# A change to a kernel

A Trainium2 kernel in Tile for eight cores. Each change is traced through the code before it is run; then its result is given, and at the end why.

## The inputs

From the reference program:

~~~python
D_MODEL = 1024
BATCH = 1
SEQ = 1024
DEPTH = 1
N_META = 16
Q_BLOCK = 128
ATT_HEADS = 8
ATT_KV_HEADS = 2
HEAD_DIM = 64
ATT_W = ATT_HEADS * HEAD_DIM
KV_W = ATT_KV_HEADS * HEAD_DIM
IDX_HEADS = 8
IDX_DIM = 64
TOPK_MAX = 256
ROPE_THETA = 10000.0
CONV_W = D_MODEL // 2
CONV_K = 3
D_FF = 256 * ((8 * D_MODEL // 3 + 255) // 256)
LN_EPS = 1e-5
DEEPNORM_ALPHA = (2.0 * DEPTH) ** 0.25
DEEPNORM_BETA = (8.0 * DEPTH) ** -0.25
PROJ_WIDTHS = (ATT_W, KV_W, KV_W, IDX_HEADS * IDX_DIM, IDX_DIM, IDX_HEADS,
               CONV_W, CONV_W, CONV_W, D_MODEL, D_MODEL)
PROJ_W = sum(PROJ_WIDTHS)
kernel_name = "hybrid_dsa_shortconv_macaron_deepnorm"
_drawn_inputs = setup_float32
def setup_float32(seed: int = 0) -> dict:
    key = jax.random.key(0)
    ks = jax.random.split(key, 20)
    f32 = jnp.float32
    def nrm(k, shape, fan_in, scale=1.0):
        return jax.random.normal(k, shape, f32) * (scale * fan_in ** -0.5)
    def gain(k):
        return 1.0 + 0.02 * jax.random.normal(k, (DEPTH, D_MODEL), f32)
    def bias(k):
        return 0.02 * jax.random.normal(k, (DEPTH, D_MODEL), f32)
    beta = DEEPNORM_BETA
    return {
        "x": jax.random.normal(ks[0], (BATCH, SEQ, D_MODEL), f32),
        "meta_tokens": jax.random.normal(ks[1], (N_META, D_MODEL), f32),
        "ffn1_w_gate": nrm(ks[2], (DEPTH, D_MODEL, D_FF), D_MODEL),
        "ffn1_w_up": nrm(ks[3], (DEPTH, D_MODEL, D_FF), D_MODEL),
        "ffn1_w_down": nrm(ks[4], (DEPTH, D_FF, D_MODEL), D_FF, beta),
        "ln1_g": gain(ks[5]),
        "ln1_b": bias(ks[6]),
        "w_in": nrm(ks[7], (DEPTH, D_MODEL, PROJ_W), D_MODEL),
        "conv_w": nrm(ks[8], (DEPTH, CONV_K, CONV_W), CONV_K),
        "w_att_out": nrm(ks[9], (DEPTH, ATT_W, D_MODEL), ATT_W, beta),
        "w_conv_out": nrm(ks[10], (DEPTH, CONV_W, D_MODEL), CONV_W, beta),
        "w_o": nrm(ks[11], (DEPTH, D_MODEL, D_MODEL), D_MODEL, beta),
        "ln2_g": gain(ks[12]),
        "ln2_b": bias(ks[13]),
        "ffn2_w_gate": nrm(ks[14], (DEPTH, D_MODEL, D_FF), D_MODEL),
        "ffn2_w_up": nrm(ks[15], (DEPTH, D_MODEL, D_FF), D_MODEL),
        "ffn2_w_down": nrm(ks[16], (DEPTH, D_FF, D_MODEL), D_FF, beta),
        "ln3_g": gain(ks[17]),
        "ln3_b": bias(ks[18]),
    }
def setup_float32(seed=0):
    import zlib
    import numpy as np
    out = dict(_drawn_inputs(seed))
    spreads = {}
    factors = {'meta_tokens': 6.29,
     'w_att_out': 2.788,
     'ln2_g': 2.864,
     'ln2_b': 2.72,
     'ln3_g': 2.875,
     'ln3_b': 2.903}
    for name, (base, spread) in spreads.items():
        noise = np.random.default_rng([zlib.crc32(name.encode()), seed]).standard_normal(out[name].shape)
        drawn = base * np.exp(spread * noise) if base else spread * noise
        out[name] = __import__('jax').numpy.asarray(drawn.astype(out[name].dtype))
    for name, factor in factors.items():
        out[name] = (out[name] * factor).astype(out[name].dtype)
    return out
def setup_inputs():
    return {k: jnp.asarray(v).astype(jnp.bfloat16) for k, v in setup_float32(0).items()}
~~~

## The kernel

This version passes the check below. Parts that the changes do not touch are left out, as marked.

~~~python
import ml_dtypes
import numpy as np
import concourse.bass as bass
import concourse.tile as tile
from concourse import mybir, dve_ops
from concourse.replica_groups import get_cc_xor_peer_info
A = mybir.AluOpType
AF = mybir.ActivationFunctionType
F32 = mybir.dt.float32
BF16 = mybir.dt.bfloat16
I32 = mybir.dt.int32
X = mybir.AxisListType.X
NM = 16
ALPHA = 2.0 ** 0.25
EPS = 1e-5
FFH = 1408
NEG = -1.0e30
TOPK = 256
CW = 64 + 64 + 4
EXT = 20
EOWN = 18
def input_shard_spec():
    return {
        "ffn1_w_gate": (None, None, "hbm"),
        "ffn1_w_up": (None, None, "hbm"),
        "ffn1_w_down": (None, "hbm", None),
    }
# ... lines 28 to 46 left out
def kernel(tc, ins, outs):
    with tc.manual_schedule(engines={mybir.EngineType.PE, mybir.EngineType.Activation, mybir.EngineType.DVE, mybir.EngineType.SP, mybir.EngineType.Pool}):
        _kernel(tc, ins, outs)
def _kernel(tc, ins, outs):
# ... lines 51 to 60 left out
    V, S, P, T = nc.vector, nc.scalar, nc.gpsimd, nc.tensor
    with (
        tc.sbuf_pool(name="wp", bufs=9) as wp,
        tc.sbuf_pool(name="cp", bufs=1) as cp,
        tc.sbuf_pool(name="ap", bufs=1) as ap,
        tc.sbuf_pool(name="ap2", bufs=2) as ap2,
        tc.psum_pool(name="ps", bufs=1) as ps,
    ):
        def big():
            return ps.tile([128, 2, 512], F32, name="b2", tag="b2", bufs=3)
        def small(dt=F32):
            return ps.tile([128, 512 if dt == F32 else 1024], dt, name="b1", tag="b1", bufs=2)
        def warm(n, where=None):
            t = small()[:] if where is None else where()[:, 0, :]
            for _ in range(n):
                T.matmul(t, wz[:, 0:128], wz[:], start=True, stop=True)
        def wslot():
            return wp.tile([128, 4096], BF16, name="w", tag="w")
        wz = cp.tile([128, 512], BF16, name="wz")
        V.memset(wz[:], 0.0)
        warm(7)
        x_own = ap.tile([128, 1024], BF16, name="x_own")
        x_oth = ap.tile([128, 1024], BF16, name="x_oth", tag="scr0")
        x_ext = ap.tile([EXT, 1024], BF16, name="x_ext")
        ident_f = ap.tile([128, 128], F32, name="ident_f")
# ... lines 86 to 95 left out
        def hold(t, trig):
            if trig is not None:
                trig[0](t[0:1, 0:1], trig[1])
        def load_gu(wg, wu, c0, n, trig=None):
            t = wslot()
            hold(t, trig)
            v = t[:, 0:16 * n].rearrange("p (h k f) -> p h k f", h=2, k=8)
            nc.sync.dma_start(out=v[:, 0], in_=wg.rearrange("(k p) f -> p k f", p=128)[:, :, c0:c0 + n])
            nc.sync.dma_start(out=v[:, 1], in_=wu.rearrange("(k p) f -> p k f", p=128)[:, :, c0:c0 + n])
            return v
        def load_rows(w, r0, nr, trig=None):
            t = wslot()
            hold(t, trig)
            v = t[:, 0:nr * 1024].rearrange("p (k f) -> p k f", k=nr)
            nc.sync.dma_start(out=v, in_=w[r0 * 128:(r0 + nr) * 128, :].rearrange("(k p) f -> p k f", p=128))
            return v
        def load_win(c0, n, trig=None):
            t = wslot()
            hold(t, trig)
            v = t[:, 0:8 * n].rearrange("p (k f) -> p k f", k=8)
            nc.sync.dma_start(out=v, in_=w_in[:, :, c0:c0 + n])
            return v
        g1, u1, d1 = ins["ffn1_w_gate"][0], ins["ffn1_w_up"][0], ins["ffn1_w_down"][0]
        f1_gu = [(load_gu(g1, u1, 256 * i, min(256, FFH - 256 * i)), min(256, FFH - 256 * i)) for i in range(6)]
        f1_d = [load_rows(d1, 0, 4), load_rows(d1, 4, 4), load_rows(d1, 8, 3)]
        craw = cp.tile([44, 128], BF16, name="craw")
# ... lines 122 to 124 left out
        percore = cp.tile([128, CW], F32, name="percore")
        nc.sync.dma_start(out=percore[:], in_=percore_d[bass.ds(pid * 128, 128), :])
        metat = cp.tile([16, 128], F32, name="metat")
# ... lines 128 to 131 left out
        w_kv = cp.tile([128, 8, 256], BF16, name="w_kv")
        nc.sync.dma_start(out=w_kv[:], in_=w_in[:, :, 512:768])
        w_ki = cp.tile([128, 8, 72], BF16, name="w_ki")
        nc.sync.dma_start(out=w_ki[:], in_=w_in[:, :, 1280:1352])
        def load_row(name, key):
            t = cp.tile([128, 1024], BF16, name=name, tag=name[0], bufs=2)
            nc.sync.dma_start(out=t[:], in_=ins[key][0:1, :].to_broadcast([128, 1024]))
            return t
        ident = cp.tile([128, 128], BF16, name="ident")
        V.tensor_copy(ident[:], ident_f[:])
        eps4 = cp.tile([128, 1], F32, name="eps4")
        V.memset(eps4[:], 4.0 * EPS)
        dum = cp.tile([128, 1], F32, name="dum")
        S.activation(dum[:], eps4[:], AF.Silu)
        ident4 = cp.tile([128, 4, 128], BF16, name="ident4")
        P.tensor_copy(ident4[:], ident[:].unsqueeze(1).to_broadcast([128, 4, 128]))
        onescol = cp.tile([128, 65], BF16, name="onescol")
        P.memset(onescol[:, 0:64], 0.0)
        P.memset(onescol[:, 64:65], 1.0)
        onesbf = cp.tile([128, 128], BF16, name="onesbf")
        P.memset(onesbf[:], 1.0 / 1024.0)
        pair_rcv = ap.tile([128, 2, 512], BF16, name="pair_rcv")
        pair_rcx = ap.tile([128, 8 * EOWN], BF16, name="pair_rcx")
        kiT = ap.tile([65, 1040], BF16, name="kiT")
        kT = [ap.tile([65, 1040], BF16, name=f"kT{g}") for g in range(2)]
        vall = ap.tile([128, 8, 130], BF16, name="vall")
        P.memset(kT[0][64:65, :], 1.0)
        P.memset(kiT[64:65, :], 0.0)
        qiT = ap.tile([65, 8, 128], BF16, name="qiT")
        P.memset(qiT[64:65, :, :], 0.0)
        P.memset(kT[1][64:65, :], 1.0)
        pair_snd = ap.tile([128, 2, 512], BF16, name="pair_snd", tag="xs")
        pair_snx = ap.tile([128, 8 * EOWN], BF16, name="pair_snx")
        vmsg = ap.tile([128, 2, 65], BF16, name="vmsg")
        P.memset(vmsg[:, :, 64:65], 1.0)
        vmeta = ap.tile([16, 2, 65], BF16, name="vmeta")
        P.memset(vmeta[:, :, 64:65], 1.0)
        ws = ap.tile([128, 32], F32, name="ws")
        for i in range(16):
            P.memset(ws[:, i:i + 1], 2.0 ** -i)
        iota8 = ap.tile([128, 9], F32, name="iota8")
# ... lines 173 to 176 left out
        with tc.collective(replica_groups=groups, shared_outs=shared, sems=7) as cc:
            xT = ap.tile([128, 8, 276], BF16, name="xT", tag="xT")
# ... lines 179 to 189 left out
            hT = ap.tile([128, 11, 276], BF16, name="hT", tag="pt")
            ft = 0
            for (w, n) in f1_gu:
                for j in range(n // 128):
# ... lines 194 to 197 left out
                    sg = ap2.tile([128, 512], BF16, name="sg")
# ... lines 199 to 202 left out
            def wd1(f):
                return f1_d[f // 4][:, f % 4, :]
            def pair_send(dst, src, sem):
                for arm in tc.SwitchCoreId([mybir.EngineType.Pool], n=128):
                    peer = get_cc_xor_peer_info(arm.logical % 128, 1, node_id_4=arm.node_id_4)
                    cc.remote_dma(dst, src, remote_sem=cc.sems[sem], pid=peer.peer_pid, routing_id=peer.peer_routing_id, dma_engine_mask=peer.peer_dma_mask)
                    n = bin(peer.peer_dma_mask).count("1")
                cc.wait_inc(cc.sems[sem], n, acquire=[dst])
# ... lines 211 to 228 left out
            pext = ap.tile([128, 8, EOWN], F32, name="pext")
# ... lines 230 to 232 left out
            ccol = cp.tile([128, 44], F32, name="ccol")
            S.copy(ccol[:], pcc[:, 0:44])
            g1c, b1c, g2c, b2c, cw = (ccol[:, 0:8], ccol[:, 8:16], ccol[:, 16:24], ccol[:, 24:32], ccol[:, 32:44])
            def ln_half(y, st, res, coef, src, h):
                sl = slice(h * 512, (h + 1) * 512)
                V.scalar_tensor_tensor(y[:, sl], res[:, sl], coef, src, op0=A.mult, op1=A.add)
                V.bn_stats(st[:, h, :], y[:, sl])
            def ln_finish(st, tagp):
                mv = ap.tile([128, 2], F32, name=tagp + "mv")
                V.bn_aggr(mv[:], st[:].rearrange("p a b -> p (a b)"))
                sd = ap.tile([128, 1], F32, name=tagp + "sd")
                S.activation(sd[:], mv[:, 1:2], AF.Sqrt, bias=eps4[:])
                rstd = ap.tile([128, 1], F32, name=tagp + "rs")
                V.reciprocal(rstd[:], sd[:])
                return mv[:, 0:1], rstd[:]
            def normalise_T(y, mu, rstd, dst, xn, gc, bc):
                for q4 in range(2):
                    sl = slice(q4 * 512, (q4 + 1) * 512)
                    V.tensor_scalar(xn[:, sl], y[:, sl], mu, rstd, op0=A.subtract, op1=A.mult)
                for q4 in range(2):
# ... lines 253 to 256 left out
                    for j in range(4):
                        d = q4 * 4 + j
                        if q4:
                            V.tensor_scalar(dst(d), tp[:, j * 128:(j + 1) * 128], gc[:, d:d + 1], bc[:, d:d + 1], op0=A.mult, op1=A.add)
                        else:
                            S.activation(dst(d), tp[:, j * 128:(j + 1) * 128], AF.Identity, scale=gc[:, d:d + 1], bias=bc[:, d:d + 1])
            y1 = ap.tile([128, 1024], F32, name="y1", tag="f4b")
            st1 = ap.tile([128, 2, 6], F32, name="st1")
# ... lines 265 to 271 left out
            cpen = ap.tile([128, 1024], BF16, name="cpen", tag="cpen")
# ... lines 273 to 275 left out
            h1T = ap.tile([128, 8, EOWN + 128], BF16, name="h1T")
            ye = ap.tile([128, 8, EOWN], F32, name="ye")
            rcx = pair_rcx[:].rearrange("p (d e) -> p d e", d=8)
            P.tensor_scalar(ye[:], xT[:, :, 2:20], 2.0 * ALPHA, None, op0=A.mult)
            P.tensor_tensor(ye[:], ye[:], pext[:], op=A.add)
            P.tensor_tensor(ye[:], ye[:], rcx, op=A.add)
            yeb = ap.tile([128, 8, 2, EOWN], BF16, name="yeb")
            P.tensor_copy(yeb[:, :, 0, :], ye[:])
# ... lines 284 to 287 left out
            cwd = ap.tile([128, 12, 128], BF16, name="cwd")
            P.tensor_tensor(cwd[:], ident[:].unsqueeze(1).to_broadcast([128, 12, 128]), cw.unsqueeze(2).to_broadcast([128, 12, 128]), op=A.mult)
            stx = ap.tile([128, 2 * EOWN], F32, name="stx")
            S.copy(stx[:], pst[:, 0:2 * EOWN])
            mean_e = stx[:, 0:EOWN]
            var_e = ap.tile([128, EOWN], F32, name="var_e")
            P.tensor_tensor(var_e[:], mean_e, mean_e, op=A.mult)
            P.tensor_tensor(var_e[:], stx[:, EOWN:2 * EOWN], var_e[:], op=A.subtract)
            P.tensor_scalar(var_e[:], var_e[:], 0.0, None, op0=A.max)
            sd_e = ap.tile([128, EOWN], F32, name="sd_e")
            S.activation(sd_e[:], var_e[:], AF.Sqrt, bias=eps4[:])
            rstd_e = ap.tile([128, EOWN], F32, name="rstd_e")
# ... lines 300 to 302 left out
            xn1 = ap.tile([128, 1024], BF16, name="xn1", tag="xn")
            normalise_T(y1, mu, rstd, lambda d: h1T[:, d, EOWN:EOWN + 128], xn1, g1c, b1c)
            V.reciprocal(rstd_e[:], sd_e[:])
            bc3 = [128, 8, EOWN]
            P.tensor_tensor(ye[:], ye[:], mean_e.unsqueeze(1).to_broadcast(bc3), op=A.subtract)
            P.tensor_tensor(ye[:], ye[:], rstd_e[:].unsqueeze(1).to_broadcast(bc3), op=A.mult)
            P.tensor_tensor(ye[:], ye[:], g1c.unsqueeze(2).to_broadcast(bc3), op=A.mult)
            P.tensor_tensor(h1T[:, :, 0:EOWN], ye[:], b1c.unsqueeze(2).to_broadcast(bc3), op=A.add)
            def own(k):
                return h1T[:, k, EOWN:EOWN + 128]
            def gate_mm(pg, w2, q4, js):
                for j in js:
                    for k in range(8):
                        T.matmul(pg[:, j * 128:(j + 1) * 128], w2[q4][:, k, j * 128:(j + 1) * 128], own(k), start=(k == 0), stop=(k == 7))
            def gate_tanh(pg, th, q4):
                S.activation(th[:, q4 * 4:q4 * 4 + 4, :], pg[:].rearrange("p (a b) -> p a b", a=4), AF.Tanh, scale=0.5)
            def gate_half(w2, th, q4):
                pg = small()
                gate_mm(pg, w2, q4, range(4))
                gate_tanh(pg, th, q4)
            pk = big()
            pq = big()
            def proj_k(k):
                T.matmul(pk[:, 0, 0:128], own(k), w_kv[:, k, 0:128], start=(k == 0), stop=False)
                T.matmul(pk[:, 0, 128:200], own(k), w_ki[:, k, :], start=False, stop=(k == 7))
                T.matmul(pk[:, 1, 0:128], own(k), w_kv[:, k, 128:256], start=(k == 0), stop=(k == 7))
            def proj_qi(k):
                T.matmul(pq[:, 0, :], own(k), w_qi[:, k, :], start=(k == 0), stop=(k == 7))
# ... lines 331 to 334 left out
            def rope(E, dst, src, nh, n, C, Sn, nm):
                s3 = src.rearrange("p (h d) -> p h d", h=nh)
                t1 = ap2.tile([128, 4, 64], F32, name=nm + "1", tag="rt1")
                E.tensor_tensor(t1[0:n, 0:nh, :], s3, C.unsqueeze(1).to_broadcast([n, nh, 64]), op=A.mult)
                t2 = ap2.tile([128, 4, 64], F32, name=nm + "2", tag="rt2")
                E.tensor_tensor(t2[0:n, 0:nh, 0:32], s3[:, :, 32:64], Sn[:, 0:32].unsqueeze(1).to_broadcast([n, nh, 32]), op=A.mult)
                E.tensor_tensor(t2[0:n, 0:nh, 32:64], s3[:, :, 0:32], Sn[:, 32:64].unsqueeze(1).to_broadcast([n, nh, 32]), op=A.mult)
                E.tensor_tensor(dst, t1[0:n, 0:nh, :], t2[0:n, 0:nh, :], op=A.add)
            kr = ap.tile([128, 3, 64], BF16, name="kr")
            rope(V, kr[:], pk[:, 0, 0:192], 3, 128, rC, rS, "rt")
            S.copy(vmsg[:, :, 0:64], pk[:, 1, 0:128].rearrange("p (g d) -> p g d", g=2))
            wi = ap.tile([128, 8], BF16, name="wi")
            S.activation(wi[:], pk[:, 0, 192:200], AF.Copy, scale=float(512.0 ** -0.5))
            kmsg = ap.tile([64, 3, 128], BF16, name="kmsg")
            for k in range(4, 8):
                proj_qi(k)
            thv = ap.tile([128, 8, 128], BF16, name="thv", tag="thv")
# ... lines 352 to 358 left out
            def r8(t):
                return t.rearrange("p (r c) -> p r c", r=8)
# ... lines 361 to 368 left out
            diag = ap.tile([128, 8, 128], BF16, name="diag", tag="diag")
            P.tensor_tensor(diag[:], ident[:].unsqueeze(1).to_broadcast([128, 8, 128]), wi[:].unsqueeze(2).to_broadcast([128, 8, 128]), op=A.mult)
            w_u = load_win(1352, 512, (S.copy, kmsg[0:1, 0, 0:1]))
            w_gc = load_win(2376, 512)
# ... lines 373 to 378 left out
            qir = ap.tile([128, 8, 64], BF16, name="qir")
# ... lines 380 to 385 left out
            pms = ap.tile([16, 192], F32, name="pms")
            S.copy(pms[:], pm[0:16, 0:192])
            S.copy(vmeta[:, :, 0:64], pm[0:16, 192:320].rearrange("p (g d) -> p g d", g=2))
            km = ap.tile([16, 3, 64], BF16, name="km")
            rope(P, km[:], pms[:], 3, 16, metat[:, 0:64], metat[:, 64:128], "pt")
            gate_mm(pg, w_gv, 0, (1, 2))
            def qi_T(q4, copy):
                tq = small(BF16)
                for j in range(4):
                    T.transpose(tq[0:64, j * 128:(j + 1) * 128], qir[:, q4 * 4 + j, :], ident[:])
                copy(qiT[0:64, q4 * 4:q4 * 4 + 4, :], tq[0:64, 0:512].rearrange("p (h t) -> p h t", h=4))
            qi_T(0, V.tensor_copy)
            gate_mm(pg, w_gv, 0, (3,))
            qi_T(1, S.copy)
            gate_tanh(pg, thv, 0)
            S.activation(thv[:, 0:4, :], thv[:, 0:4, :], AF.Copy, bias=1.0)
            warm(1, big)
            qT = [ap.tile([65, 4, 128], BF16, name=f"qT{g}") for g in range(2)]
            for g in range(2):
                P.memset(qT[g][64:65, :, :], 0.0)
            top_b = ap.tile([128, 1], F32, name="top_b")
            P.memset(top_b[:], 1.0e25)
            sc = ap.tile([128, 1040], F32, name="sc", tag="f4b")
            mx = ap.tile([128, 8], F32, name="mx")
            psc = {}
            rls = {}
            def score_logits(c, hp):
                pi = big()
                for e in range(2):
                    T.matmul(pi[:, e, :], qiT[:, 2 * hp + e, :], kiT[:, 16 + c * 512:16 + (c + 1) * 512], start=True, stop=True)
                rl = ap2.tile([128, 2, 512], BF16, name="rl", tag="rl", bufs=3)
                if hp % 2:
                    V.tensor_scalar(rl[:], pi[:], 0.0, None, op0=A.max)
                else:
                    S.activation(rl[:], pi[:], AF.Relu)
                rls[c, hp] = rl
            def score_acc(c, hp):
                if hp == 0:
                    psc[c] = small()
                for e in range(2):
                    h = 2 * hp + e
                    T.matmul(psc[c][:], diag[:, h, :], rls[c, hp][:, e, :], start=(h == 0), stop=(h == 7))
            def half_stats(c):
                V.custom_op(dve_ops.TENSOR_TENSOR_REDUCE_ADD_MAX, out=sc[:, 16 + c * 512:16 + (c + 1) * 512], in0=psc[c][:], in1=cpen[:, c * 512:(c + 1) * 512], s0=-3.0e38, s1=1.0, accum_out=mx[:, c:c + 1])
                V.tensor_reduce(mx[:, 4 + c:5 + c], psc[c][:], axis=X, op=A.min)
            seq = [(c, hp) for c in range(2) for hp in range(4)]
            for i in range(3):
                score_logits(*seq[i])
            for i, (c, hp) in enumerate(seq):
                score_acc(c, hp)
                if i == 3:
                    half_stats(0)
                if i + 3 < 8:
                    score_logits(*seq[i + 3])
                if i == 4:
                    tkm = big()[:].bitcast(BF16)[:, 0, :]
                    for j in range(3):
                        T.transpose(tkm[0:64, j * 16:(j + 1) * 16], km[:, j, :], ident[0:16, 0:16])
                    S.copy(kiT[0:64, 0:16], tkm[0:64, 32:48])
                    S.copy(kT[0][0:64, 0:16], tkm[0:64, 0:16])
                    S.copy(kT[1][0:64, 0:16], tkm[0:64, 16:32])
                if i == 5:
                    pimm = big()
                    for h in range(8):
                        T.matmul(pimm[:, 0, h * 16:(h + 1) * 16], qiT[:, h, :], kiT[:, 0:16], start=True, stop=True)
                    rm = ap.tile([128, 128], BF16, name="rm")
                    S.activation(rm[:], pimm[:, 0, 0:128], AF.Relu)
            for h in range(8):
                T.matmul(pimm[:, 1, 0:16], diag[:, h, :], rm[:, h * 16:(h + 1) * 16], start=(h == 0), stop=(h == 7))
            half_stats(1)
            V.tensor_copy(sc[:, 0:16], pimm[:, 1, 0:16])
            V.reduce_max(mx[:, 2:3], sc[:, 0:16], axis=X)
            V.tensor_reduce(mx[:, 6:7], sc[:, 0:16], axis=X, op=A.min)
            hi = ap.tile([128, 1], F32, name="hi")
            lo = ap.tile([128, 1], F32, name="lo")
            V.reduce_max(hi[:], mx[:, 0:3], axis=X)
            V.tensor_reduce(lo[:], mx[:, 4:7], axis=X, op=A.min)
            wd = ap.tile([128, 1], F32, name="wd")
            V.tensor_tensor(wd[:], hi[:], lo[:], op=A.subtract)
            V.tensor_scalar(wd[:], wd[:], 1.0625, 1e-30, op0=A.mult, op1=A.max)
            V.scalar_tensor_tensor(lo[:], wd[:], -1.0 / 32.0, lo[:], op0=A.mult, op1=A.add)
            xs = ap.tile([128, 1040], BF16, name="xs", tag="xs")
            junk = ap.tile([128, 1040], BF16, name="junk")
            cnt = ap.tile([128, 1], F32, name="cnt")
            dd = ap.tile([128, 1], F32, name="dd")
            tt = ap.tile([128, 1], F32, name="tt")
            steps = ap.tile([128, 32], F32, name="steps")
            V.tensor_scalar(xs[:], sc[:], lo[:], None, op0=A.subtract)
            V.tensor_scalar(steps[:, 0:16], ws[:, 0:16], wd[:], None, op0=A.mult)
            V.tensor_copy(tt[:], steps[:, 1:2])
            def bisect(first, last):
                for i in range(first, last + 1):
                    V.tensor_scalar(junk[:], xs[:], tt[:], 0.0, op0=A.is_ge, op1=A.add, accum_out=cnt[:])
                    V.tensor_scalar(dd[:], cnt[:], float(TOPK) - 0.5, -0.5, op0=A.is_ge, op1=A.add)
                    V.scalar_tensor_tensor(tt[:], dd[:], steps[:, i:i + 1], tt[:], op0=A.mult, op1=A.add)
            bisect(1, 8)
            cen = ap.tile([128, 1], F32, name="cen")
            V.tensor_tensor(cen[:], lo[:], tt[:], op=A.add)
            V.tensor_scalar(xs[:], sc[:], cen[:], None, op0=A.subtract)
            V.memset(tt[:], 0.0)
            bisect(8, 11)
            top = ap.tile([128, 9], F32, name="top")
            ub = ap.tile([128, 1], F32, name="ub")
            V.scalar_tensor_tensor(ub[:], steps[:, 12:13], 1.0, tt[:], op0=A.mult, op1=A.add)
            V.tensor_scalar(junk[:], xs[:], ub[:], 0.0, op0=A.is_ge, op1=A.add, accum_out=cnt[:])
            lb = ap.tile([128, 1], F32, name="lb")
            V.scalar_tensor_tensor(lb[:], steps[:, 12:13], -1.0625, tt[:], op0=A.mult, op1=A.add)
            V.tensor_tensor(lb[:], lb[:], cen[:], op=A.add)
            zz = ap.tile([128, 1040], F32, name="zz", tag="f4a")
            V.scalar_tensor_tensor(zz[:], junk[:], NEG, sc[:], op0=A.mult, op1=A.add)
            rk = ap.tile([128, 1], F32, name="rk")
            V.tensor_scalar(rk[:], cnt[:], -1.0, float(TOPK), op0=A.mult, op1=A.add)
            V.tensor_scalar(rk[:], rk[:], 9.0, None, op0=A.min)
            V.max(out=top[:, 0:8], in_=zz[:])
            V.tensor_copy(top[:, 8:9], lb[:])
            pick = ap.tile([128, 9], F32, name="pick")
            thr = ap.tile([128, 1], F32, name="thr")
            V.scalar_tensor_tensor(pick[:], iota8[:], rk[:], top[:], op0=A.is_equal, op1=A.mult, accum_out=thr[:])
            V.tensor_tensor(thr[:], thr[:], lb[:], op=A.max)
            pen = ap.tile([128, 1040], BF16, name="pen", tag="cpen")
            V.tensor_scalar(pen[:], sc[:], thr[:], NEG, op0=A.is_lt, op1=A.mult)
            pq = small()
            for k in range(8):
                T.matmul(pq[:], own(k), w_q[:, k, :], start=(k == 0), stop=(k == 7))
            qs = ap.tile([128, 512], F32, name="qs", tag="scr0")
            S.copy(qs[:], pq[:])
            qr = ap.tile([128, 8, 64], BF16, name="qr")
            uc = ap.tile([128, 4, 132], BF16, name="uc")
            gb = ap.tile([128, 4, 128], BF16, name="gb")
            for c in range(4):
                if c % 2 == 0:
                    rope(P, qr[:, c * 2:c * 2 + 4, :], qs[:, c * 128:(c + 2) * 128], 4, 128, rC, rS, "pt")
                puc = big()
                cs = slice(c * 128, (c + 1) * 128)
                for k in range(8):
                    T.matmul(puc[:, 0, 0:132], w_u[:, k, cs], h1T[:, k, 14:146], start=(k == 0), stop=(k == 7))
                for k in range(8):
                    T.matmul(puc[:, 1, 0:132], w_gc[:, k, cs], h1T[:, k, 14:146], start=(k == 0), stop=(k == 7))
                for k in range(8):
                    T.matmul(puc[:, 0, 256:384], w_gb[:, k, cs], own(k), start=(k == 0), stop=(k == 7))
                uS = ap2.tile([128, 132], F32, name="uS")
                S.copy(uS[:], puc[:, 0, 0:132])
                cS = ap2.tile([128, 132], F32, name="cS")
                S.copy(cS[:], puc[:, 1, 0:132])
                P.tensor_tensor(uc[:, c, :], uS[:], cS[:], op=A.mult)
                S.copy(gb[:, c, :], puc[:, 0, 256:384])
            gate_half(w_gv, thv, 1)
            S.activation(thv[:, 4:8, :], thv[:, 4:8, :], AF.Copy, bias=1.0)
            w_ao = load_rows(ins["w_att_out"][0], 0, 4)
            w_oo = [load_rows(ins["w_o"][0], 0, 4), load_rows(ins["w_o"][0], 4, 4)]
            g2, u2, d2 = ins["ffn2_w_gate"][0], ins["ffn2_w_up"][0], ins["ffn2_w_down"][0]
            lg = wslot()[:].rearrange("p (h c) -> p h c", h=4)
            f2_gu = [load_gu(g2, u2, 256 * i, 256) for i in range(2)]
            halo = ap.tile([128, 4, 2], F32, name="halo")
            P.tensor_scalar(halo[:], uc[:, :, 0:2], selA, None, op0=A.mult)
            halo2 = ap.tile([128, 4, 2], F32, name="halo2")
            P.tensor_scalar(halo2[:], uc[:, :, 2:4], selB, None, op0=A.mult)
            P.tensor_tensor(uc[:, :, 2:4], halo[:], halo2[:], op=A.add)
            cv = ap.tile([128, 4, 128], BF16, name="cv")
            pcv = small()
            for c in range(4):
                for j in range(3):
                    T.matmul(pcv[:, c * 128:(c + 1) * 128], cwd[:, 4 * j + c, :], uc[:, c, 2 + j:130 + j], start=(j == 0), stop=(j == 2))
            cvs = ap2.tile([128, 4, 128], F32, name="cvs", tag="rl", bufs=3)
            S.copy(cvs[:], pcv[:].rearrange("p (a b) -> p a b", a=4))
            P.tensor_tensor(cv[:], cvs[:], gb[:], op=A.mult)
            tha = ap.tile([128, 8, 128], BF16, name="tha", tag="tha")
            tq = small(BF16)
            for h in range(8):
                T.transpose(tq[0:64, h * 128:(h + 1) * 128], qr[:, h, :], ident[:])
            for g in range(2):
                S.copy(qT[g][0:64, :, :], tq[0:64, g * 512:(g + 1) * 512].rearrange("p (h t) -> p h t", h=4))
            gate_half(w_ga, tha, 0)
            pls = {}
            def L(h):
                g, j = h // 4, h % 4
                pl = big()
                for c in range(2):
                    T.matmul(pl[:, c, :], qT[g][:, j, :], kT[g][:, 16 + c * 512:16 + (c + 1) * 512], start=True, stop=True)
                if g:
                    pls[h] = lg[:, j, :]
                elif h == 0:
                    pls[h] = ap.tile([128, 1024], BF16, name="lg0", tag="diag")[:]
                elif h < 3:
                    pls[h] = ap2.tile([128, 1024], BF16, name="lg1", tag="rl", bufs=3)[:]
                else:
                    pls[h] = mk[:, 1, :]
                S.copy(pls[h], pl[:].rearrange("p a b -> p (a b)"))
            L(4)
            L(5)
            yc = ap.tile([128, 8, 128], BF16, name="yc", tag="yc")
            for q4 in range(2):
                py = small()
                for j in range(4):
                    d = q4 * 4 + j
                    for k in range(4):
                        T.matmul(py[:, j * 128:(j + 1) * 128], w_co[:, k, d * 128:(d + 1) * 128], cv[:, k, :], start=(k == 0), stop=(k == 3))
                S.copy(yc[:, q4 * 4:q4 * 4 + 4, :], py[:].rearrange("p (a b) -> p a b", a=4))
            L(6)
            gate_half(w_ga, tha, 1)
            L(7)
            plm = small()
            for h in range(8):
                T.matmul(plm[:, h * 16:(h + 1) * 16], qT[h // 4][:, h % 4, :], kT[h // 4][:, 0:16], start=True, stop=True)
            S.activation(dum[:], eps4[:], AF.Exp)
            P.tensor_tensor(thv[:], thv[:], yc[:], op=A.mult)
            pcs = ap.tile([128, 2, 512], F32, name="pcs", tag="xT")
            def conv_out(h):
                pc = big()[:, 0, :] if h else small()[:]
                for k in range(8):
                    T.matmul(pc, thv[:, k, :], w_oo[k // 4][:, k % 4, h * 512:(h + 1) * 512], start=(k == 0), stop=(k == 7))
                S.copy(pcs[:, h, :], pc)
            g3r, b3r = load_row("g3r", "ln3_g"), load_row("b3r", "ln3_b")
            f2_gu += [load_gu(g2, u2, 256 * i, 256) for i in range(2, 5)]
            lm = ap.tile([128, 8, 16], F32, name="lm")
            mm = ap.tile([128, 2, 8], F32, name="mm")
            PT = ap.tile([128, 9, 1024], BF16, name="PT", tag="pt")
            attn = ap.tile([128, 8, 64], BF16, name="attn")
            mneg = ap.tile([128, 8], F32, name="mneg")
            def rowmax(h):
                V.custom_op(dve_ops.TENSOR_TENSOR_REDUCE_ADD_MAX, out=junk[:, 0:1024], in0=pls[h], in1=pen[:, 16:1040], s0=-3.0e38, s1=1.0, accum_out=mm[:, 1, h:h + 1])
            def diagmax(p):
                hs = slice(2 * p, 2 * p + 2)
                V.tensor_tensor(mneg[:, hs], mm[:, 0, hs], mm[:, 1, hs], op=A.max)
                md = ap.tile([128, 2, 128], BF16, name=f"md{p}")
                for e in range(2):
                    V.tensor_scalar(md[:, e, :], ident[:], mneg[:, 2 * p + e:2 * p + e + 1], -1.0, op0=A.mult, op1=A.mult)
                return md
            def putmax(p):
                g, j = p // 2, 2 * (p % 2)
                pmr = misc
                T.matmul(pmr[0:65, 0:256], onescol[:], mds[p][:].rearrange("p a b -> p (a b)"), start=True, stop=True)
                S.copy(qT[g][64:65, j:j + 2, :], pmr[64:65, 0:256].rearrange("p (a b) -> p a b", a=2))
            def E(p, q):
                g, j = p // 2, 2 * (p % 2)
                qv = qT[g][:, j:j + 2, :].rearrange("p a b -> p (a b)")
                iv = ident4[:, 0:2, :].rearrange("p a b -> p (a b)")
                cols = slice(p * 256, (p + 1) * 256)
                if q == 2:
                    pm_ = misc
                    T.matmul(pm_[0:16, :], kT[g][:, 0:16], qT[g][:].rearrange("p a b -> p (a b)"), start=True, stop=False)
                    T.matmul(pm_[0:16, :], pen[:, 0:16], ident4[:].rearrange("p a b -> p (a b)"), start=False, stop=True)
                    S.activation(PT[0:16, 8, g * 512:(g + 1) * 512], pm_[0:16, :], AF.Exp, scale=0.125)
                    return
                pl = big()
                for e in range(4):
                    c0 = 16 + (4 * q + e) * 128
                    o_ = pl[:, e // 2, (e % 2) * 256:(e % 2) * 256 + 256]
                    T.matmul(o_, kT[g][:, c0:c0 + 128], qv, start=True, stop=(g == 0))
                    if g:
                        T.matmul(o_, pen[:, c0:c0 + 128], iv, start=False, stop=True)
                S.activation(PT[:, 4 * q:4 * q + 4, cols], pl[:].rearrange("p a (b c) -> p (a b) c", b=2), AF.Exp, scale=0.125)
            pas = {}
            def PV(p):
                g = p // 2
                pav = pas[g][:, 0:260].rearrange("p (h d) -> p h d", h=4)
                for h in (2 * p, 2 * p + 1):
                    for t in range(9):
                        m = 128 if t < 8 else 16
                        vv = vall[:, t, g * 65:(g + 1) * 65] if t < 8 else vmeta[:, g, :]
                        T.matmul(pav[:, h % 4, :], PT[0:m, t, h * 128:(h + 1) * 128], vv, start=(t == 0), stop=(t == 8))
            def PVout(g):
                pav = pas[g][:, 0:260].rearrange("p (h d) -> p h d", h=4)
                rc = ap2.tile([128, 4, 1], F32, name="rc")
                V.reciprocal(rc[:], pav[:, :, 64:65])
                V.tensor_tensor(attn[:, g * 4:g * 4 + 4, :], pav[:, :, 0:64], rc[:].to_broadcast([128, 4, 64]), op=A.mult)
            attT = ap.tile([128, 4, 128], BF16, name="attT")
            def att_T(g):
                ta = small(BF16)
                for c in range(2):
                    T.transpose(ta[:, c * 128:(c + 1) * 128], attn[:, 4 * g + 2 * c:4 * g + 2 * c + 2, :], ident[:])
                V.tensor_copy(attT[:, 2 * g:2 * g + 2, :], ta[:, 0:256].rearrange("p (a b) -> p a b", a=2))
            def att_out(g):
                for q4 in range(2):
                    for j in range(4):
                        d = q4 * 4 + j
                        for k in (2 * g, 2 * g + 1):
                            T.matmul(py[:, q4, j * 128:(j + 1) * 128], w_ao[:, k, d * 128:(d + 1) * 128], attT[:, k, :], start=(k == 2 and j == 0), stop=(k == 1 and j == 3))
            mk = ap.tile([128, 2, 1024], BF16, name="mk", tag="f4a")
            L(0), L(1)
            conv_out(0)
            L(2), L(3)
            tm = small(BF16)
            for t in range(8):
                T.transpose(tm[:, t * 128:(t + 1) * 128], pen[:, 16 + t * 128:144 + t * 128], ident[:])
            S.activation(mk[:, 0, :], tm[:], AF.Relu, bias=top_b[:])
            V.tensor_tensor(lm[:], plm[:, 0:128].rearrange("p (h m) -> p h m", h=8), pen[:, 0:16].unsqueeze(1).to_broadcast([128, 8, 16]), op=A.add)
            V.tensor_reduce(mm[:, 0, :], lm[:], axis=X, op=A.max)
            h1 = ap.tile([128, 1024], F32, name="h1", tag="h1")
            P.tensor_tensor(h1[:], xn1[:], g1r[:], op=A.mult)
            P.tensor_tensor(h1[:], h1[:], b1r[:], op=A.add)
            P.tensor_scalar(h1[:], h1[:], 2.0 * ALPHA, None, op0=A.mult)
            mds = {}
            def masked(p):
                for q in range(2):
                    pt = PT[:, 4 * q:4 * q + 4, p * 256:(p + 1) * 256].rearrange("p t (h q) -> p t h q", h=2)
                    mv = mk[:, 0, q * 512:(q + 1) * 512].rearrange("p (t q) -> p t q", t=4).unsqueeze(2).to_broadcast([128, 4, 2, 128])
                    V.tensor_tensor(pt, pt, mv, op=A.min)
            for p in (2, 3, 0, 1):
                rowmax(2 * p)
                rowmax(2 * p + 1)
                mds[p] = diagmax(p)
            misc = small()
            pas[1] = small()
            putmax(2)
            E(2, 0), E(2, 1)
            putmax(3)
            E(3, 0), E(3, 1), E(3, 2)
            PV(2)
            conv_out(1)
            P.tensor_tensor(h1[:], h1[:], pcs[:].rearrange("p a b -> p (a b)"), op=A.add)
            putmax(0)
            E(0, 0), E(0, 1)
            PV(3)
            masked(0)
            PVout(1)
            putmax(1)
            E(1, 0), E(1, 1), E(1, 2)
            S.activation(dum[:], eps4[:], AF.Sqrt)
            masked(1)
            att_T(1)
            py = big()
            att_out(1)
            pas[0] = small()
            PV(0), PV(1)
            PVout(0)
            att_T(0)
            att_out(0)
            f2_gu.append(load_gu(g2, u2, 256 * 5, 256))
            mg = ap.tile([128, 8, 128], BF16, name="mg", tag="yc")
            for (d0, d1) in ((0, 2), (2, 4), (4, 8)):
                q4, e = d0 // 4, d0 % 4
                V.scalar_tensor_tensor(mg[:, d0:d1, :], tha[:, d0:d1, :], 1.0, py[:, q4, e * 128:(e + d1 - d0) * 128].rearrange("p (a b) -> p a b", b=128), op0=A.add, op1=A.mult)
            po = [big(), big()]
            for (h, ks) in ((0, range(4)), (1, range(4)), (0, range(4, 8)), (1, range(4, 8))):
                for k in ks:
                    T.matmul(po[h][:, 0, :], mg[:, k, :], w_oo[k // 4][:, k % 4, h * 512:(h + 1) * 512], start=(k == 0), stop=(k == 7))
            y2 = ap.tile([128, 1024], F32, name="y2", tag="f4b")
            st2 = ap.tile([128, 2, 6], F32, name="st2")
            for h in range(2):
                ln_half(y2, st2, h1, 1.0, po[h][:, 0, :], h)
            mu2, rstd2 = ln_finish(st2, "l2")
            warm(12)
            S.activation(dum[:], eps4[:], AF.Silu)
            xn2 = ap.tile([128, 1024], BF16, name="xn2", tag="xn")
            h2T = ap.tile([128, 8, 128], BF16, name="h2T", tag="tha")
            normalise_T(y2, mu2, rstd2, lambda d: h2T[:, d, :], xn2, g2c, b2c)
            h2 = ap.tile([128, 1024], F32, name="h2", tag="h1")
            P.tensor_tensor(h2[:], xn2[:], g2r[:], op=A.mult)
            P.tensor_tensor(h2[:], h2[:], b2r[:], op=A.add)
        every = ap.tile([128, 8, 1024], BF16, name="every", tag="pt")
        with tc.collective(replica_groups=groups, shared_outs=[every[:]], sems=4) as cc:
            hT2 = ap.tile([128, 22, 128], BF16, name="hT2", tag="hT2")
            f2_d = []
            for i in range(11):
                w = f2_gu[i]
                pgu = big()
                for h in range(2):
                    for j in range(2):
                        for k in range(8):
                            T.matmul(pgu[:, h, j * 128:(j + 1) * 128], w[:, h, k, j * 128:(j + 1) * 128], h2T[:, k, :], start=(k == 0), stop=(k == 7))
                sg = ap2.tile([128, 512], BF16, name="sg")
                S.activation(sg[:, 0:256], pgu[:, 0, 0:256], AF.Silu)
                V.tensor_tensor(hT2[:, 2 * i:2 * i + 2, :], sg[:, 0:256].rearrange("p (a b) -> p a b", a=2), pgu[:, 1, 0:256].rearrange("p (a b) -> p a b", a=2), op=A.mult)
                while len(f2_gu) + len(f2_d) < min(17, 9 + i + 1):
                    if len(f2_gu) < 11:
                        f2_gu.append(load_gu(g2, u2, 256 * len(f2_gu), 256))
                    else:
                        f2_d.append(load_rows(d2, 4 * len(f2_d), min(4, 22 - 4 * len(f2_d))))
            S.activation(dum[:], eps4[:], AF.Sqrt)
            y3 = ap.tile([128, 1024], F32, name="y3", tag="f4b")
            st3 = ap.tile([128, 4, 6], F32, name="st3")
            for (c0, n) in ((0, 512), (512, 256), (768, 256)):
                dst = big()[:, 0, 0:n]
                for f in range(22):
                    T.matmul(dst, hT2[:, f, :], f2_d[f // 4][:, f % 4, c0:c0 + n], start=(f == 0), stop=(f == 21))
                V.scalar_tensor_tensor(y3[:, c0:c0 + n], h2[:, c0:c0 + n], 2.0 * ALPHA, dst, op0=A.mult, op1=A.add)
                for c in range(c0, c0 + n, 256):
                    V.bn_stats(st3[:, c // 256, :], y3[:, c:c + 256])
            mu3, rstd3 = ln_finish(st3, "l3")
            nmr = ap.tile([128, 1], F32, name="nmr")
            V.scalar_tensor_tensor(nmr[:], mu3, -1.0, rstd3, op0=A.mult, op1=A.mult)
            o = ap.tile([128, 1024], BF16, name="o", tag="yc")
            xn3 = ap.tile([128, 3, 256], BF16, name="xn3")
            def send(c):
                sl = slice(c * 256, (c + 1) * 256)
                for arm in tc.SwitchCoreId([mybir.EngineType.Pool], n=128):
                    r = arm.logical % 8
                    if r:
                        peer = get_cc_xor_peer_info(arm.logical % 128, r, node_id_4=arm.node_id_4)
                        cc.remote_dma(every[:, r, sl], o[:, sl], remote_sem=cc.sems[c], pid=peer.peer_pid, routing_id=peer.peer_routing_id, dma_engine_mask=peer.peer_dma_mask)
                    elif c == 0:
                        cc.wait_entry_barrier(synchronizes=[every[:]])
            for c in range(1, 4):
                S.activation(xn3[:, c - 1, :], y3[:, c * 256:(c + 1) * 256], AF.Identity, scale=rstd3, bias=nmr[:])
            for c in range(4):
                sl = slice(c * 256, (c + 1) * 256)
                if c:
                    V.tensor_tensor(xn3[:, c - 1, :], xn3[:, c - 1, :], g3r[:, sl], op=A.mult)
                    V.tensor_tensor(o[:, sl], xn3[:, c - 1, :], b3r[:, sl], op=A.add)
                else:
                    V.scalar_tensor_tensor(y3[:, sl], y3[:, sl], mu3, g3r[:, sl], op0=A.subtract, op1=A.mult)
                    V.scalar_tensor_tensor(o[:, sl], y3[:, sl], rstd3, b3r[:, sl], op0=A.mult, op1=A.add)
                send(c)
            for arm in tc.SwitchCoreId([mybir.EngineType.Pool, mybir.EngineType.SP], n=128):
                if arm.logical % 8 == 0:
                    n = sum(bin(get_cc_xor_peer_info(arm.logical % 128, b, node_id_4=arm.node_id_4).peer_dma_mask).count("1") for b in range(1, 8))
                    for c in range(4):
                        cc.wait_inc(cc.sems[c], n, acquire=[every[:, :, c * 256:(c + 1) * 256]])
                    nc.sync.dma_start(out=out[0][0:128, :], in_=o[:])
                    for c in range(4):
                        sl = slice(c * 256, (c + 1) * 256)
                        nc.sync.dma_start(out=out[0][128:1024, sl].rearrange("(r p) d -> p r d", p=128), in_=every[:, 1:8, sl])
~~~

## The check

Each version is built for the chip and then run in the instruction-level simulator with its race detector on. The run must end, and the outputs must be finite and agree with the reference within bounds. A version can fail by a data race, a semaphore race, a deadlock, NaN or inf, wrong values, a read of memory that it has not written, or a refusal by the build. The simulator fills memory that was never written with NaN and refuses most reads of bytes that still belong to an earlier tile. Tile gives a tile its slot at its first write; tiles of one tag take their slots in the order in which the code first writes them, while other ready work may be reordered; a deadlock over slots is found when the kernel is built.

## Change 1, to the kernel above

~~~diff
--- before.py
+++ after.py
@@ -557,6 +557,7 @@
                 S.copy(qT[g][0:64, :, :], tq[0:64, g * 512:(g + 1) * 512].rearrange("p (h t) -> p h t", h=4))
             gate_half(w_ga, tha, 0)
             pls = {}
+            lgp = [ap.tile([128, 2, 1024], BF16, name=f"lgp{p}", tag=t) for p, t in ((0, "hT2"), (1, "f4a"))]
             def L(h):
                 g, j = h // 4, h % 4
                 pl = big()
@@ -564,12 +565,8 @@
                     T.matmul(pl[:, c, :], qT[g][:, j, :], kT[g][:, 16 + c * 512:16 + (c + 1) * 512], start=True, stop=True)
                 if g:
                     pls[h] = lg[:, j, :]
-                elif h == 0:
-                    pls[h] = ap.tile([128, 1024], BF16, name="lg0", tag="diag")[:]
-                elif h < 3:
-                    pls[h] = ap2.tile([128, 1024], BF16, name="lg1", tag="rl", bufs=3)[:]
                 else:
-                    pls[h] = mk[:, 1, :]
+                    pls[h] = lgp[h // 2][:, h % 2, :]
                 S.copy(pls[h], pl[:].rearrange("p a b -> p (a b)"))
             L(4)
             L(5)
@@ -661,7 +658,7 @@
                         d = q4 * 4 + j
                         for k in (2 * g, 2 * g + 1):
                             T.matmul(py[:, q4, j * 128:(j + 1) * 128], w_ao[:, k, d * 128:(d + 1) * 128], attT[:, k, :], start=(k == 2 and j == 0), stop=(k == 1 and j == 3))
-            mk = ap.tile([128, 2, 1024], BF16, name="mk", tag="f4a")
+            mk = ap.tile([128, 1, 1024], BF16, name="mk", tag="diag")
             L(0), L(1)
             conv_out(0)
             L(2), L(3)
@@ -674,35 +671,53 @@
             h1 = ap.tile([128, 1024], F32, name="h1", tag="h1")
             P.tensor_tensor(h1[:], xn1[:], g1r[:], op=A.mult)
             P.tensor_tensor(h1[:], h1[:], b1r[:], op=A.add)
+            mds = {}
+            def masked(p, q):
+                pt = PT[:, 4 * q:4 * q + 4, p * 256:(p + 1) * 256].rearrange("p t (h q) -> p t h q", h=2)
+                mv = mk[:, 0, q * 512:(q + 1) * 512].rearrange("p (t q) -> p t q", t=4).unsqueeze(2).to_broadcast([128, 4, 2, 128])
+                V.tensor_tensor(pt, pt, mv, op=A.min)
+            penb = pen[:, 16:1040].unsqueeze(1).to_broadcast([128, 2, 1024])
+            for p in (0, 1):
+                P.tensor_tensor(lgp[p][:], lgp[p][:], penb, op=A.add)
+            def fold(p):
+                t = lgp[p]
+                n = 512
+                while n >= 32:
+                    V.tensor_tensor(t[:, :, 0:n], t[:, :, 0:n], t[:, :, n:2 * n], op=A.max)
+                    n //= 2
+                V.tensor_reduce(mm[:, 1, 2 * p:2 * p + 2], t[:, :, 0:32], axis=X, op=A.max)
             P.tensor_scalar(h1[:], h1[:], 2.0 * ALPHA, None, op0=A.mult)
-            mds = {}
-            def masked(p):
-                for q in range(2):
-                    pt = PT[:, 4 * q:4 * q + 4, p * 256:(p + 1) * 256].rearrange("p t (h q) -> p t h q", h=2)
-                    mv = mk[:, 0, q * 512:(q + 1) * 512].rearrange("p (t q) -> p t q", t=4).unsqueeze(2).to_broadcast([128, 4, 2, 128])
-                    V.tensor_tensor(pt, pt, mv, op=A.min)
-            for p in (2, 3, 0, 1):
+            P.tensor_tensor(h1[:], h1[:], pcs[:].rearrange("p a b -> p (a b)"), op=A.add)
+            conv_out(1)
+            for p in (2, 3):
                 rowmax(2 * p)
                 rowmax(2 * p + 1)
+                mds[p] = diagmax(p)
+            for p in (0, 1):
+                fold(p)
                 mds[p] = diagmax(p)
             misc = small()
             pas[1] = small()
             putmax(2)
             E(2, 0), E(2, 1)
             putmax(3)
-            E(3, 0), E(3, 1), E(3, 2)
+            E(3, 0), E(3, 1)
+            putmax(0)
+            E(3, 2)
+            E(0, 0)
+            masked(0, 0)
             PV(2)
-            conv_out(1)
-            P.tensor_tensor(h1[:], h1[:], pcs[:].rearrange("p a b -> p (a b)"), op=A.add)
-            putmax(0)
-            E(0, 0), E(0, 1)
+            E(0, 1)
+            masked(0, 1)
             PV(3)
-            masked(0)
+            putmax(1)
             PVout(1)
-            putmax(1)
-            E(1, 0), E(1, 1), E(1, 2)
+            E(1, 0)
+            masked(1, 0)
+            E(1, 1)
+            masked(1, 1)
+            E(1, 2)
             S.activation(dum[:], eps4[:], AF.Sqrt)
-            masked(1)
             att_T(1)
             py = big()
             att_out(1)
~~~

### Trace

1. Hunks in diff order.
   - After `gate_half(w_ga, tha, 0)`: `lgp`, two `[128, 2, 1024]` BF16 tiles on tags `hT2` and `f4a`.
   - In `L(h)`: heads 0 to 3 go to `lgp[h // 2][:, h % 2, :]` instead of tags `diag`, `rl` and `mk[:, 1, :]`.
   - `mk` becomes `[128, 1, 1024]` on tag `diag`.
   - `masked` takes `(p, q)`. Two Pool adds of `penb` into `lgp` and a Vector `fold` replace `rowmax` for heads 0 to 3.
   - `P.tensor_tensor(h1[:], h1[:], pcs[:]...)` and `conv_out(1)` move up ahead of the row maxima, and their mutual order changes.
   - `putmax`, `E`, `masked` and `PV` are interleaved differently.

2. Slots of `lgp`. Does either new tile overflow or meet a live owner of its tag? Each is 2 x 1024 x 2 = 4096 bytes per partition. `hT2` later needs 22 x 128 x 2 = 5632, and `zz` on `f4a` is 1040 x 4 = 4160, so neither slot grows because of these tiles. `zz` was last read by `V.max(out=top[:, 0:8], in_=zz[:])`, long before `L(2)` first writes `lgp[1]`. `hT2` is first written in the second collective, after `fold(0)` has finished with `lgp[0]`. No cycle appears: `lgp` readers wait for nothing written by the later owner.

3. `mk` on `diag`. It takes 2048 bytes, the size of `diag`'s 8 x 128 x 2. The last readers of `diag` are the `pimm[:, 1, 0:16]` matmuls, ahead of `half_stats(1)`. `S.activation(mk[:, 0, :], tm[:], AF.Relu, bias=top_b[:])` is the first write of `mk`, and only index 0 is now used anywhere. This closes.

4. `L` by hand. h=0 gives `lgp[0][:, 0, :]`, h=1 gives `lgp[0][:, 1, :]`, h=2 gives `lgp[1][:, 0, :]`, h=3 gives `lgp[1][:, 1, :]`. The calls `L(0), L(1)` and `L(2), L(3)` all precede the Pool adds, so both halves of both tiles are written before `P.tensor_tensor(lgp[p][:], lgp[p][:], penb, op=A.add)`. The operands are SBUF only, which suits Pool, since the Trainium skill's PSUM page bars GpSimd from PSUM. `pen` columns 16 to 1039 are 1024 wide, matching `penb`.

5. `fold`. First trip n=512 compares columns 0:512 with 512:1024. A middle trip n=128 compares 0:128 with 128:256. The last trip n=32 compares 0:32 with 32:64, and n becomes 16 and the loop ends. The reduction over 0:32 therefore holds the maximum of all 1024 columns, and its `[128, 2]` result lands in `mm[:, 1, 2p:2p+2]`. A masked entry is about -1e30, finite in BF16; an unmasked one adds 0 and is unchanged. In-place halves write exactly the elements read as `in0`, and `in1` lies outside the output. `diagmax(p)` then reads `mm[:, 1, hs]`, written. `rowmax(4..7)` still serves p=2 and 3.

6. The `h1` addition. Who writes `pcs` before it is read? The allocation is `pcs = ap.tile([128, 2, 512], F32, name="pcs", tag="xT")`, and the only printed writer is `S.copy(pcs[:, h, :], pc)` inside `conv_out(h)`. `conv_out(0)` comes between `L(0), L(1)` and `L(2), L(3)`; it writes `pcs[:, 0, :]`, bytes 0 to 2047 of the slot. In the old code `conv_out(1)` came next among these, and only after it `P.tensor_tensor(h1[:], h1[:], pcs[:].rearrange("p a b -> p (a b)"), op=A.add)`.

   The new text reads:
   `P.tensor_tensor(h1[:], h1[:], pcs[:].rearrange("p a b -> p (a b)"), op=A.add)`
   `conv_out(1)`
   The Pool add takes all 1024 columns, hence `pcs[:, 1, :]`, bytes 2048 to 4095, whose only writer is issued afterwards.

7. Can dependency tracking rescue that order? Tracking goes by the order in which the code issues accesses. The later `S.copy` into `pcs[:, 1, :]` is a write after the Pool read, so it is made to wait for that read; the read does not wait for it. The schedule is also manual for Pool and Activation. On every schedule, therefore, the add meets the second half unwritten. The slot formerly held `xT`, 8 x 276 x 2 = 4416 bytes, so bytes 2048 to 4095 were occupied by that tile. This is a read of another tile's data; were the bytes treated as fresh, it would be memory never written under `pcs`. Columns 512 to 1023 of `h1` would be wrong for LayerNorm 2 in any event.

8. Does a build-time deadlock come first? `conv_out(1)` uses `big()` and its copy waits for the Pool add. That add waits for the two `lgp` adds, which wait for the `L(0)` to `L(3)` copies on Activation. All those copies precede `conv_out(1)`'s copy on Activation. `pen` is finished earlier on Vector. No cycle forms.

9. PSUM small slots. `plm`, `conv_out(0)`'s `pc`, `tm`, then `misc` and `pas[1]` share two buffers. `plm` is released by the `lm` addition, `pc` by the copy to `pcs`, and `tm` by the Relu into `mk`. All three releases precede `putmax(2)`. `att_T(1)` asks for a small slot while `misc` and `pas[1]` are held: `pas[1]` ends with `PVout(1)`, and `misc`'s last uses are `putmax(1)` and `E(1, 2)`, both ahead of it. `py = big()` and `pas[0]` follow as before. No deadlock is seen.

10. Reordered attention. `putmax(0)` writes `qT[0][64:65, 0:2, :]` before `E(0, 0)`, and `E(3, 2)` between them reads `qT[1]` and `kT[1]`. `E(1, 2)` reads all of `qT[0]` after `putmax(1)`. `masked(0, 0)` clamps PT tiles 0 to 3 after `E(0, 0)` wrote them, and `masked(1, 1)` follows `E(1, 1)`. `PV(0), PV(1)` come after every mask. `misc` is reused serially, each matmul waiting for the previous evacuation. These close.

11. Operand rules. The fold's `tensor_tensor` operands are SBUF BF16 starting at partition 0, so no quadrant mismatch arises. The broadcast source `penb` is read only. No low-precision sum is added; the reductions are maxima. Nothing printed points to a refusal.

12. Weighing: the slot moves, the fold and the reordering of `E` hold. The Pool read of `pcs[:, 1, :]` ahead of its only printed writer is certain on every schedule, and it is caught at the read, before any NaN or wrong value reaches an output. The forecast is a failure by reading memory unwritten under this tile and last held by an earlier one.

Verdict before the run: it reads memory that it has not written, or goes out of bounds (chance of passing: 3 in 100).

### Result

The version read memory that it had not written, or went out of bounds.

~~~text
concourse.bass_interp.WorkerFailure: Worker process crashed during simulation: 1 (exit code 1), 2 (exit code 1), 3 (exit code 1), 4 (exit code 1), 5 (exit code 1), 6 (exit code 1), 7 (exit code 1), 8 (exit code 1)
Worker 1 raised RuntimeError: Attempt to read data for sbuf tensor pcs_1839 (id: 166) accessed memory that's potentially conflicting with
- xT_231 (line 178, id: 44)
(The other workers' errors are in this exception's `raised`, and on stderr.)
~~~

## Trying a fix

Steps 6 and 7 of the trace found this fault: the message's pcs_1839 is the `pcs` tile on tag `xT`, the conflicting tile is `xT`, and the unwritten half is `pcs[:, 1, :]`. A repair has to issue `conv_out(1)` before the `h1` addition that reads both halves.

~~~diff
--- before.py
+++ after.py
@@ -688,6 +688,6 @@
                 V.tensor_reduce(mm[:, 1, 2 * p:2 * p + 2], t[:, :, 0:32], axis=X, op=A.max)
             P.tensor_scalar(h1[:], h1[:], 2.0 * ALPHA, None, op0=A.mult)
+            conv_out(1)
             P.tensor_tensor(h1[:], h1[:], pcs[:].rearrange("p a b -> p (a b)"), op=A.add)
-            conv_out(1)
             for p in (2, 3):
                 rowmax(2 * p)
~~~

With `conv_out(1)` first, its copy fills `pcs[:, 1, :]` and the Pool addition waits for it. The copy needs only `thv`, `w_oo` and one of three `big()` slots, all available without that addition, so no cycle appears. The remaining risk is a second fault in the `lgp` tiles, in `fold` or in the interleaved `E` and `masked` calls. The recount of tags and of the two small slots shows none, so a pass is likely. Chance of passing: 90 in 100.

The patched version passed the check.

The pass confirms that both halves of `pcs` are written before the `h1` addition, and that no later fault shows in this check; the patched version was not run on a chip. The patch cures the fault by restoring the order of writer before reader. It gives up no part of the change: `conv_out(1)` and the addition both stay ahead of the row maxima. The `lgp` adds, `fold` and the interleaving passed together; no run tested one alone.

## Why change 1 failed

The deciding rule is that a dependency follows the order in which accesses are written. A copy written after the read waits for the read, never the reverse, so no schedule could supply the second half in time.

In the original kernel `conv_out(1)` stood directly before the addition, so its copy was the earlier access and the addition waited for it.

A chip would be harmed too, by the code's order (not run): `h1` columns 512 to 1023 would have added to them `xT`'s old BF16 bits read as F32 instead of the projected values, ahead of the second layer norm.

The trace in hindsight. The forecast before the first run was right, and steps 6 and 7 decided it.

Step 11 is false in "No low-precision sum is added": the change adds two Pool `op=A.add` instructions that write BF16 into `lgp[0]` and `lgp[1]`. They are elementwise, and the patched version keeps them.

The patched version differs from the failing one only in the position of `conv_out(1)`, so its pass settles, for the check, the doubts closed in steps 2 to 5 and 9 to 11: tags, fold, small PSUM slots, reordered masks and legality. Step 8 concerns the order that only the failing version has; that version was built and reached the simulator, so no slot deadlock came first. Steps 2 and 3 rest on the printed owners of `f4a`, `hT2` and `diag`. No second fault was named.

To carry over. When a change moves a consumer of a tile that a helper fills one part per call, match the consumer's full slice against the helper calls issued before it, and note which earlier tile of the same tag owned any part left unwritten.
